# Reassigning PSUM banks for the router logits and the expert loop's gather and transpose stages, with the matching PE waits

A Trainium2 kernel in raw Bass, reviewed for correctness before it was run.

## The reference

~~~python
import math
import jax
import jax.numpy as jnp
from jax import lax
import numpy as np
D_MODEL = 1024
BATCH = 1
SEQ = 256
DEPTH = 1
DEC_BATCH = 1
DEC_SEQ = 32
PAST_LEN = 256
CHUNK = 64
HEAD_DIM = 64
ATTN_SCALE = HEAD_DIM ** -0.5
A_HEADS = 4
A_WIDTH = A_HEADS * HEAD_DIM
A_PREV_CHUNKS = 8
A_REACH = A_PREV_CHUNKS * CHUNK
A_REL_CLIP = 128
B_HEADS = 8
B_KV_HEADS = 2
B_GROUP = B_HEADS // B_KV_HEADS
B_WIDTH = B_HEADS * HEAD_DIM
B_KV_WIDTH = B_KV_HEADS * HEAD_DIM
B_WINDOW = 128
B_PREV_CHUNKS = B_WINDOW // CHUNK
T5_BUCKETS = 32
T5_MAX_DISTANCE = 128
C_CH = D_MODEL // 4
CONV_W = 31
MIX_WIDTH = A_WIDTH + B_WIDTH + C_CH
IN_PROJ_WIDTH = 3 * A_WIDTH + B_WIDTH + 2 * B_KV_WIDTH + 2 * C_CH
SPLIT_POINTS = (A_WIDTH, 2 * A_WIDTH, 3 * A_WIDTH, 3 * A_WIDTH + B_WIDTH,
                3 * A_WIDTH + B_WIDTH + B_KV_WIDTH, 3 * A_WIDTH + B_WIDTH + 2 * B_KV_WIDTH)
N_EXPERTS = 32
TOP_K = 4
D_FF = D_MODEL
SWIGLU_LIMIT = 7.0
SWIGLU_ALPHA = 1.702
EXPERT_BLOCK = 128
DEEPNORM_ALPHA = (2 * DEPTH) ** 0.25
DEEPNORM_BETA = (8 * DEPTH) ** -0.25
LN_EPS = 1e-5
NEG_INF = -1e30
kernel_name = 'hybrid_streaming_encoder_step'
def layer_norm(x, g, b):
    xf = x.astype(jnp.float32)
    mu = jnp.mean(xf, axis=-1, keepdims=True)
    var = jnp.mean(jnp.square(xf - mu), axis=-1, keepdims=True)
    y = (xf - mu) * lax.rsqrt(var + LN_EPS) * g.astype(jnp.float32) + b.astype(jnp.float32)
    return y.astype(x.dtype)
def chunk_band(x, n_prev):
    b, t = x.shape[:2]
    nc = t // CHUNK
    xc = x.reshape(b, nc, CHUNK, *x.shape[2:])
    xp = jnp.concatenate([jnp.zeros((b, n_prev, CHUNK) + x.shape[2:], x.dtype), xc], axis=1)
    idx = np.arange(nc)[:, None] + np.arange(n_prev + 1)[None, :]
    return xp[:, idx].reshape(b, nc, (n_prev + 1) * CHUNK, *x.shape[2:])
def band_valid(nc, n_prev):
    return (np.arange(nc)[:, None] - n_prev + np.arange((n_prev + 1) * CHUNK)[None, :] // CHUNK) >= 0
def band_rel(n_prev):
    return np.arange((n_prev + 1) * CHUNK)[None, :] - n_prev * CHUNK - np.arange(CHUNK)[:, None]
def cache_rel(n_cache, s):
    return np.concatenate([np.arange(n_cache) - n_cache, np.arange(s)])[None, :] - np.arange(s)[:, None]
def clipped_rel_bias(rel, table):
    idx = np.clip(rel, -A_REL_CLIP, A_REL_CLIP) + A_REL_CLIP
    return jnp.moveaxis(table[idx].astype(jnp.float32), -1, 0)
def t5_bucket(rel):
    nb = T5_BUCKETS // 2
    max_exact = nb // 2
    n = np.abs(rel)
    nf = np.maximum(n, 1).astype(np.float32)
    large = max_exact + (np.log(nf / max_exact) / math.log(T5_MAX_DISTANCE / max_exact)
                         * (nb - max_exact)).astype(np.int32)
    large = np.minimum(large, nb - 1)
    return np.where(rel > 0, nb, 0) + np.where(n < max_exact, n, large)
def t5_rel_bias(rel, table):
    return jnp.moveaxis(table[t5_bucket(rel)].astype(jnp.float32), -1, 0)
def sink_softmax(logits, sink):
    m = jnp.maximum(jnp.max(logits, axis=-1, keepdims=True), sink)
    e = jnp.exp(logits - m)
    return e / (jnp.sum(e, axis=-1, keepdims=True) + jnp.exp(sink - m))
def glu(g):
    a, gate = jnp.split(g, 2, axis=-1)
    return a * jax.nn.sigmoid(gate)
def project_heads(h, w_in):
    b, t = h.shape[:2]
    qa, ka, va, qb, kb, vb, g = jnp.split(h @ w_in, list(SPLIT_POINTS), axis=-1)
    heads = lambda a, n: a.reshape(b, t, n, HEAD_DIM)
    return (heads(qa, A_HEADS), heads(ka, A_HEADS), heads(va, A_HEADS),
            heads(qb, B_HEADS), heads(kb, B_KV_HEADS), heads(vb, B_KV_HEADS), glu(g))
def band_attention_a_prompt(q, k, v, table):
    b, t = q.shape[:2]
    nc = t // CHUNK
    qc = q.reshape(b, nc, CHUNK, A_HEADS, HEAD_DIM)
    kb, vb = chunk_band(k, A_PREV_CHUNKS), chunk_band(v, A_PREV_CHUNKS)
    logits = jnp.einsum('bcqhd,bckhd->bhcqk', qc, kb).astype(jnp.float32) * ATTN_SCALE
    logits = logits + clipped_rel_bias(band_rel(A_PREV_CHUNKS), table)[None, :, None]
    logits = jnp.where(band_valid(nc, A_PREV_CHUNKS)[None, None, :, None, :], logits, NEG_INF)
    p = jax.nn.softmax(logits, axis=-1).astype(v.dtype)
    return jnp.einsum('bhcqk,bckhd->bcqhd', p, vb).reshape(b, t, A_WIDTH)
def band_attention_a_sample(q, k_all, v_all, n_cache, table):
    b, s = q.shape[:2]
    logits = jnp.einsum('bqhd,bkhd->bhqk', q, k_all).astype(jnp.float32) * ATTN_SCALE
    logits = logits + clipped_rel_bias(cache_rel(n_cache, s), table)[None]
    p = jax.nn.softmax(logits, axis=-1).astype(v_all.dtype)
    return jnp.einsum('bhqk,bkhd->bqhd', p, v_all).reshape(b, s, A_WIDTH)
def window_attention_b_prompt(q, k, v, table, sinks):
    b, t = q.shape[:2]
    nc = t // CHUNK
    qc = q.reshape(b, nc, CHUNK, B_KV_HEADS, B_GROUP, HEAD_DIM)
    kb, vb = chunk_band(k, B_PREV_CHUNKS), chunk_band(v, B_PREV_CHUNKS)
    logits = jnp.einsum('bcqngd,bcknd->bngcqk', qc, kb).astype(jnp.float32) * ATTN_SCALE
    bias = t5_rel_bias(band_rel(B_PREV_CHUNKS), table).reshape(B_KV_HEADS, B_GROUP, CHUNK, -1)
    logits = logits + bias[None, :, :, None]
    logits = jnp.where(band_valid(nc, B_PREV_CHUNKS)[None, None, None, :, None, :], logits, NEG_INF)
    sink = sinks.astype(jnp.float32).reshape(B_KV_HEADS, B_GROUP)[None, :, :, None, None, None]
    p = sink_softmax(logits, sink).astype(v.dtype)
    return jnp.einsum('bngcqk,bcknd->bcqngd', p, vb).reshape(b, t, B_WIDTH)
def window_attention_b_sample(q, k_all, v_all, n_cache, table, sinks):
    b, s = q.shape[:2]
    qg = q.reshape(b, s, B_KV_HEADS, B_GROUP, HEAD_DIM)
    logits = jnp.einsum('bqngd,bknd->bngqk', qg, k_all).astype(jnp.float32) * ATTN_SCALE
    bias = t5_rel_bias(cache_rel(n_cache, s), table).reshape(B_KV_HEADS, B_GROUP, s, -1)
    logits = logits + bias[None]
    sink = sinks.astype(jnp.float32).reshape(B_KV_HEADS, B_GROUP)[None, :, :, None, None]
    p = sink_softmax(logits, sink).astype(v_all.dtype)
    return jnp.einsum('bngqk,bknd->bqngd', p, v_all).reshape(b, s, B_WIDTH)
def conv_module_tail(u_ext, conv_w, conv_b, ln_g, ln_b):
    y = lax.conv_general_dilated(u_ext, conv_w[:, None, :].astype(u_ext.dtype), window_strides=(1,),
                                 padding='VALID', dimension_numbers=('NWC', 'WIO', 'NWC'),
                                 feature_group_count=C_CH)
    return jax.nn.silu(layer_norm(y + conv_b, ln_g, ln_b))
def mixer_prompt(h, w_in, w_out, rel_a, t5_table, sinks, conv_w, conv_b, cln_g, cln_b):
    b, t = h.shape[:2]
    qa, ka, va, qb, kb, vb, u = project_heads(h, w_in)
    oa = band_attention_a_prompt(qa, ka, va, rel_a)
    ob = window_attention_b_prompt(qb, kb, vb, t5_table, sinks)
    u_ext = jnp.concatenate([jnp.zeros((b, CONV_W - 1, C_CH), u.dtype), u], axis=1)
    oc = conv_module_tail(u_ext, conv_w, conv_b, cln_g, cln_b)
    out = jnp.concatenate([oa, ob, oc], axis=-1) @ w_out
    na, nb = min(A_REACH, t), min(B_WINDOW, t)
    state = (ka[:, t - na:], va[:, t - na:], kb[:, t - nb:], vb[:, t - nb:], u_ext[:, -(CONV_W - 1):])
    return out, state
def mixer_sample(h, ca_k, ca_v, cb_k, cb_v, conv_state,
                 w_in, w_out, rel_a, t5_table, sinks, conv_w, conv_b, cln_g, cln_b):
    qa, ka, va, qb, kb, vb, u = project_heads(h, w_in)
    na, nb = ca_k.shape[1], cb_k.shape[1]
    ka_all = jnp.concatenate([ca_k, ka], axis=1)
    va_all = jnp.concatenate([ca_v, va], axis=1)
    kb_all = jnp.concatenate([cb_k, kb], axis=1)
    vb_all = jnp.concatenate([cb_v, vb], axis=1)
    oa = band_attention_a_sample(qa, ka_all, va_all, na, rel_a)
    ob = window_attention_b_sample(qb, kb_all, vb_all, nb, t5_table, sinks)
    u_ext = jnp.concatenate([conv_state, u], axis=1)
    oc = conv_module_tail(u_ext, conv_w, conv_b, cln_g, cln_b)
    out = jnp.concatenate([oa, ob, oc], axis=-1) @ w_out
    state = (ka_all[:, -na:], va_all[:, -na:], kb_all[:, -nb:], vb_all[:, -nb:], u_ext[:, -(CONV_W - 1):])
    return out, state
def moe_ffn(h, w_router, b_router, w_e_in, b_e_in, w_e_out, b_e_out):
    b, t, d = h.shape
    n_tok = b * t
    n_assign = n_tok * TOP_K
    tok = h.reshape(n_tok, d)
    logits = (tok @ w_router).astype(jnp.float32) + b_router.astype(jnp.float32)
    top_val, top_idx = lax.top_k(logits, TOP_K)
    gate = jax.nn.softmax(top_val, axis=-1)
    flat_e = top_idx.reshape(n_assign)
    order = jnp.argsort(flat_e)
    sorted_e = flat_e[order]
    counts = jnp.bincount(flat_e, length=N_EXPERTS)
    padded = (counts + EXPERT_BLOCK - 1) // EXPERT_BLOCK * EXPERT_BLOCK
    pad_end = jnp.cumsum(padded)
    pad_start = pad_end - padded
    grp_start = jnp.cumsum(counts) - counts
    slot_sorted = pad_start[sorted_e] + jnp.arange(n_assign) - grp_start[sorted_e]
    slot = jnp.zeros((n_assign,), jnp.int32).at[order].set(slot_sorted.astype(jnp.int32))
    n_blocks = -(-n_assign // EXPERT_BLOCK) + N_EXPERTS
    rows = jnp.zeros((n_blocks * EXPERT_BLOCK, d), tok.dtype).at[slot].set(jnp.repeat(tok, TOP_K, axis=0))
    block_e = jnp.minimum(jnp.searchsorted(pad_end, jnp.arange(n_blocks) * EXPERT_BLOCK, side='right'),
                          N_EXPERTS - 1)
    def expert_block(args):
        xb, e = args
        hid = xb @ w_e_in[e] + b_e_in[e]
        x_glu, x_lin = jnp.split(hid, 2, axis=-1)
        x_glu = jnp.minimum(x_glu, SWIGLU_LIMIT)
        x_lin = jnp.clip(x_lin, -SWIGLU_LIMIT, SWIGLU_LIMIT)
        act = x_glu * jax.nn.sigmoid(SWIGLU_ALPHA * x_glu) * (x_lin + 1.0)
        return act @ w_e_out[e] + b_e_out[e]
    out_rows = lax.map(expert_block, (rows.reshape(n_blocks, EXPERT_BLOCK, d), block_e))
    picked = out_rows.reshape(n_blocks * EXPERT_BLOCK, d)[slot].reshape(n_tok, TOP_K, d)
    y = jnp.einsum('nk,nkd->nd', gate.astype(picked.dtype), picked)
    return y.reshape(b, t, d)
def trunk_layer(x, c, mixer, w_ada, b_ada, ln_g, ln_b, w_router, b_router, w_e_in, b_e_in, w_e_out, b_e_out):
    mod = jax.nn.silu(c) @ w_ada + b_ada
    sh1, sc1, g1, sh2, sc2, g2 = jnp.split(mod[:, None, :], 6, axis=-1)
    mix, state = mixer(x * (1.0 + sc1) + sh1)
    x = layer_norm(DEEPNORM_ALPHA * x + g1 * mix, ln_g[0], ln_b[0])
    ffn = moe_ffn(x * (1.0 + sc2) + sh2, w_router, b_router, w_e_in, b_e_in, w_e_out, b_e_out)
    x = layer_norm(DEEPNORM_ALPHA * x + g2 * ffn, ln_g[1], ln_b[1])
    return x, state
def setup_inputs(seed: int = 0) -> dict:
    key = jax.random.key(seed)
    ks = jax.random.split(key, 32)
    f32 = jnp.float32
    def normal(k, shape, scale):
        return jax.random.normal(k, shape, f32) * scale
    a_cache = min(A_REACH, PAST_LEN)
    b_cache = min(B_WINDOW, PAST_LEN)
    return {
        'x_prompt': normal(ks[0], (BATCH, SEQ, D_MODEL), 1.0),
        'x_sample': normal(ks[1], (DEC_BATCH, DEC_SEQ, D_MODEL), 1.0),
        'cache_a_k': normal(ks[2], (DEPTH, DEC_BATCH, a_cache, A_HEADS, HEAD_DIM), 1.0),
        'cache_a_v': normal(ks[3], (DEPTH, DEC_BATCH, a_cache, A_HEADS, HEAD_DIM), 1.0),
        'cache_b_k': normal(ks[4], (DEPTH, DEC_BATCH, b_cache, B_KV_HEADS, HEAD_DIM), 1.0),
        'cache_b_v': normal(ks[5], (DEPTH, DEC_BATCH, b_cache, B_KV_HEADS, HEAD_DIM), 1.0),
        'state_conv': normal(ks[6], (DEPTH, DEC_BATCH, CONV_W - 1, C_CH), 0.5),
        'c_prompt': normal(ks[7], (BATCH, D_MODEL), 1.0),
        'c_sample': normal(ks[8], (DEC_BATCH, D_MODEL), 1.0),
        'w_in': normal(ks[9], (DEPTH, D_MODEL, IN_PROJ_WIDTH), D_MODEL ** -0.5),
        'w_out': normal(ks[10], (DEPTH, MIX_WIDTH, D_MODEL), MIX_WIDTH ** -0.5 * DEEPNORM_BETA),
        'rel_bias_a': normal(ks[11], (DEPTH, 2 * A_REL_CLIP + 1, A_HEADS), 0.1),
        't5_bias': normal(ks[12], (T5_BUCKETS, B_HEADS), 0.1),
        'sinks': normal(ks[13], (DEPTH, B_HEADS), 0.5),
        'conv_w': normal(ks[14], (DEPTH, CONV_W, C_CH), CONV_W ** -0.5),
        'conv_b': normal(ks[15], (DEPTH, C_CH), 0.02),
        'conv_ln_g': 1.0 + normal(ks[16], (DEPTH, C_CH), 0.05),
        'conv_ln_b': normal(ks[17], (DEPTH, C_CH), 0.02),
        'w_ada': normal(ks[18], (DEPTH, D_MODEL, 6 * D_MODEL), 0.5 * D_MODEL ** -0.5),
        'b_ada': normal(ks[19], (DEPTH, 6 * D_MODEL), 0.02),
        'ln_g': 1.0 + normal(ks[20], (DEPTH, 2, D_MODEL), 0.05),
        'ln_b': normal(ks[21], (DEPTH, 2, D_MODEL), 0.02),
        'w_router': normal(ks[22], (DEPTH, D_MODEL, N_EXPERTS), D_MODEL ** -0.5),
        'b_router': normal(ks[23], (DEPTH, N_EXPERTS), 0.01),
        'w_e_in': normal(ks[24], (DEPTH, N_EXPERTS, D_MODEL, 2 * D_FF), D_MODEL ** -0.5),
        'b_e_in': normal(ks[25], (DEPTH, N_EXPERTS, 2 * D_FF), 0.02),
        'w_e_out': normal(ks[26], (DEPTH, N_EXPERTS, D_FF, D_MODEL), D_FF ** -0.5 * DEEPNORM_BETA),
        'b_e_out': normal(ks[27], (DEPTH, N_EXPERTS, D_MODEL), 0.02),
    }
def reference(x_prompt, x_sample, cache_a_k, cache_a_v, cache_b_k, cache_b_v, state_conv,
              c_prompt, c_sample, w_in, w_out, rel_bias_a, t5_bias, sinks, conv_w, conv_b,
              conv_ln_g, conv_ln_b, w_ada, b_ada, ln_g, ln_b, w_router, b_router,
              w_e_in, b_e_in, w_e_out, b_e_out):
    xp, xs = x_prompt, x_sample
    states_p, states_s = [], []
    for l in range(DEPTH):
        mix_w = (w_in[l], w_out[l], rel_bias_a[l], t5_bias, sinks[l],
                 conv_w[l], conv_b[l], conv_ln_g[l], conv_ln_b[l])
        ffn_w = (w_ada[l], b_ada[l], ln_g[l], ln_b[l], w_router[l], b_router[l],
                 w_e_in[l], b_e_in[l], w_e_out[l], b_e_out[l])
        xp, sp = trunk_layer(xp, c_prompt, lambda h: mixer_prompt(h, *mix_w), *ffn_w)
        xs, ss = trunk_layer(
            xs, c_sample,
            lambda h: mixer_sample(h, cache_a_k[l], cache_a_v[l], cache_b_k[l], cache_b_v[l],
                                   state_conv[l], *mix_w),
            *ffn_w)
        states_p.append(sp)
        states_s.append(ss)
    a_k_p, a_v_p, b_k_p, b_v_p, conv_p = (jnp.stack(z) for z in zip(*states_p))
    a_k_s, a_v_s, b_k_s, b_v_s, conv_s = (jnp.stack(z) for z in zip(*states_s))
    return (xp, xs, a_k_p, a_v_p, b_k_p, b_v_p, conv_p, a_k_s, a_v_s, b_k_s, b_v_s, conv_s)
_drawn_inputs = setup_inputs
def setup_inputs(seed=0):
    import zlib
    import numpy as np
    out = dict(_drawn_inputs(seed))
    spreads = {}
    factors = {'rel_bias_a': 47.662,
     't5_bias': 38.113,
     'sinks': 64.0,
     'conv_b': 8.0,
     'conv_ln_g': 8.0,
     'conv_ln_b': 48.296,
     'b_router': 32.351,
     'b_e_in': 29.338,
     'b_e_out': 21.685}
    for name, (base, spread) in spreads.items():
        noise = np.random.default_rng([zlib.crc32(name.encode()), seed]).standard_normal(out[name].shape)
        drawn = base * np.exp(spread * noise) if base else spread * noise
        out[name] = jnp.asarray(drawn.astype(out[name].dtype))
    for name, factor in factors.items():
        out[name] = (out[name] * factor).astype(out[name].dtype)
    return out
~~~

## The kernel before

This version failed with a data race:

~~~text
PsumBankConflict: PSUM bank conflict (core 0): DVE READ(bank1) and the earlier PE WRITE(bank1) both use PSUM bank 1, partitions 0-31, and nothing orders them: the earlier instruction is PE instruction #542 and engine DVE is only synchronized with PE instructions through #534. Two engines may not access one 2048-byte PSUM bank within the same 32-partition quadrant at the same time, reads included and whether or not their bytes overlap (here partitions 0-127 on PE and 0-127 on DVE): the bank is one single-ported RAM per partition and the hardware does not arbitrate. On trn2 the NEFF runs to completion and NRT reports TRAINIUM_NC_ERROR_TYPE_PSUM_COLLISION (NRT_EXEC_COMPLETED_WITH_ERR, code 1004), a colliding read can return corrupted data and a colliding Activation or DVE write is mostly dropped; measured for every pairing of a PE write, an Activation read or write and a DVE read or write in one block, clean across quadrants and across banks. Order the two with a semaphore wait, or put them on different banks. (neuron-cc's scheduler fences such pairs, in a pass concourse does not run; Tile serializes the accesses to each PSUM bank.)
Prior Instruction I-2634 :  PE Matmult out=[dt.float32@bank1_set+32:[[512, 128], [1, 32]]] in=[dt.float32@wr_set+224:[[256, 128], [1, 32]], dt.float32@mt_set+2144:[[4096, 128], [1, 128]]] start_tensor_calc=False stop_tensor_calc=True tile_size=(128, 128) tile_position=(0, 0)  update:S[lg_done]++1
[cut]
~~~

Parts that the change does not touch are left out, as marked.

~~~python
import math
from contextlib import ExitStack
import numpy as np
import concourse.bass as bass
from concourse import mybir
F32 = mybir.dt.float32
BF16 = mybir.dt.bfloat16
I32 = mybir.dt.int32
ALU = mybir.AluOpType
ACT = mybir.ActivationFunctionType
AX_X = mybir.AxisListType.X
P = 128
D = 1024
DK = D // P
SEQ, DEC, PAST = 256, 32, 256
NTOK = SEQ + DEC
TS = [128, 128, 32]
T0 = [0, 128, 256]
GROUP = [0, 0, 1]
CHUNK = 64
HD = 64
SCALE = HD ** -0.5
AH, BH = 4, 8
A_CLIP = 128
BCACHE = 128
SA_K, SB_K = PAST + DEC, BCACHE + DEC
T5_BUCKETS, T5_MAX = 32, 128
C_CH = 256
CONV_W = 31
PADW = CONV_W - 1
U_S = PADW + SEQ
U_LEN = U_S + PADW + DEC
Y_LEN = U_LEN - PADW
NE, TOPK = 32, 4
SLOTS = 64
LIMIT = 7.0
SW_ALPHA = 1.702
ALPHA = 2 ** 0.25
EPS = 1e-5
NEG = -1e30
EXT = 512
# ... lines 42 to 53 left out
def hybrid_streaming_encoder_step(nc, x_prompt, x_sample, cache_a_k, cache_a_v, cache_b_k, cache_b_v, state_conv,
# ... lines 55 to 60 left out
    with ExitStack() as ctx:
        def sb(name, shape, dt=F32):
            return ctx.enter_context(nc.sbuf_tensor(name, shape, dt))
        def sem(name):
            return ctx.enter_context(nc.semaphore(name))
# ... lines 66 to 69 left out
        XY = sb("xy", [P, 3, D])
        HB = sb("hb", [P, 3584])
        B3 = sb("b3", [96, 3 * D], BF16)
        MT = sb("mt", [P, 4096])
# ... lines 74 to 164 left out
        bank = [ctx.enter_context(nc.psum_tensor(f"bank{j}", [P, 512], F32)) for j in range(8)]
# ... lines 166 to 204 left out
        ATT = [("A", t, j) for t in range(2) for j in range(2)] + [("B", t, i) for t in range(2) for i in range(4)] \
            + [("SA", 2, 0), ("SB", 2, 0), ("SB", 2, 1)]
        NATT = len(ATT)
        PROJ = ["gg0", "ga0", "gg1", "ga1", "k0", "k1", "q0", "q1", "qb0", "qb1", "qb2", "qb3", "kb"]
        PIECE = {"g": 0, "k": 1, "q": 1, "qb": 2, "kb": 3}
        QK_AT = {"q0": 0, "q1": 1, "k0": 2, "k1": 3, "qb0": 4, "qb1": 5, "qb2": 6, "qb3": 7, "kb": 8}
        NPROJ = len(PROJ) + 3
        W_K, W_VA, W_QB, W_KB, W_VB, W_G = 256, 512, 768, 1280, 1408, 1536
        J_CS, J_KA, J_KB = 0, 1, 2
        J_H = 3
        J_Y = J_H + 6
        J_KT = J_Y + 2
        J_U = J_KT + 3
        J_Z = J_U + 1
        J_H2 = J_Z + 2
        N_OUT = 4 + 4 + 4 + 3
# ... lines 221 to 233 left out
        def _(sp):
# ... lines 235 to 315 left out
            for t in range(3):
                sp.dma_start(x1_fin[0:TS[t], t, :], x1_dram[T0[t]:T0[t] + TS[t], :]).then_inc(ld["final"], 16)
            sp.dma_start(g2b[:, 0, :], mod_dram[0:1, 5 * D:6 * D].to_broadcast([P, D])).then_inc(ld["final"], 16)
            sp.dma_start(g2b[0:32, 1, :], mod_dram[1:2, 5 * D:6 * D].to_broadcast([32, D])).then_inc(ld["final"], 16)
# ... lines 320 to 387 left out
        def _(eng):
# ... lines 389 to 416 left out
            eng.dma_start(vb_c, cache_b_v[0, 0].rearrange("p h d -> p (h d)")).then_inc(ld["v"], 16)
            eng.dma_start(wr[:, :, :], w_router[0].rearrange("(k p) e -> p k e", p=P)).then_inc(ld["wr"], 16)
            eng.dma_start(brb[:, :], b_router[0:1, :].to_broadcast([P, NE])).then_inc(ld["wr"], 16)
            for src, dst, n in ((cache_a_k, o_ak_s, PAST), (cache_a_v, o_av_s, PAST), (cache_b_k, o_bk_s, BCACHE), (cache_b_v, o_bv_s, BCACHE)):
                eng.dma_start(dst[0, 0, 0:n - DEC].rearrange("p h d -> p (h d)"), src[0, 0, DEC:n].rearrange("p h d -> p (h d)"))\
# ... lines 422 to 450 left out
            for n, name in enumerate(PROJ + ["v0", "v1", "v2"]):
# ... lines 452 to 455 left out
                elif name[:2] == "ga":
                    c = int(name[2])
                    link(a.activation(uext[:, c, PADW:U_S], ps[:, 0:SEQ], ACT.Copy))
                    ins = a.activation(uext[:, c, U_S + PADW:U_LEN], ps[:, SEQ:NTOK], ACT.Copy)
                elif name[0] == "v":
                    t = int(name[1])
                    ins = a.activation(vtok[0:TS[t], t, :], ps[0:TS[t], 0:384], ACT.Copy)
                else:
                    scale = SCALE if name[0] == "q" else 1.0
                    ins = a.activation(qkT[:, QK_AT[name], :], ps[:, 0:NTOK], ACT.Copy, scale=scale)
                ins.then_inc(proj_used, 1)
            eng.wait_ge(conv_var, 1)
# ... lines 468 to 500 left out
            def copy_pT(s):
# ... lines 502 to 506 left out
                if t < 2:
                    w = 2 * P * (t + 1)
                    a.activation(pT[:, 0:w], bank[6][:, 0:w], ACT.Copy).then_inc(pT_copied, 1)
                else:
                    w = nk // P * P
                    link(a.activation(pT[:, 0:w], bank[6][:, 0:w], ACT.Copy))
                    a.activation(pT[0:32, w:w + P], bank[6][0:32, w:w + P], ACT.Copy).then_inc(pT_copied, 1)
            exps(0)
            for s in range(NATT):
# ... lines 516 to 520 left out
            for t in range(3):
# ... lines 522 to 524 left out
                eng.wait_ge(x1_ready, t + 1)
                eng.dma_start(x1_dram[T0[t]:T0[t] + n, :], XY[0:n, t, :]).then_inc(ld["x1s"], 16)
                for j in range(2):
                    eng.wait_ge(h2T_done, 2 * t + j + 1)
                    a.activation(hT[:, 4 * j:4 * j + 4, T0[t]:T0[t] + n],
                                 bank[2 + j][:, :].rearrange("p (k t) -> p k t", k=4)[:, :, 0:n], ACT.Copy).then_inc(h2T_copied, 1)
                first = hb[0:n, t, 0, :] if t < 2 else hb_s[0:32, :]
                a.activation(first, h2row[0:n, :], ACT.Copy).then_inc(part1, 1)
                eng.wait_ge(res1, t + 1)
                if t < 2:
                    a.activation(hb[:, t, 1, :], h2row, ACT.Copy).then_inc(part2, 1)
                else:
                    link(a.activation(hb_s[32:64, :], h2row[0:32, :], ACT.Copy))
                    a.activation(hb_mid, h2row[0:32, :], ACT.Copy).then_inc(part2, 1)
                eng.wait_ge(res2, t + 1)
                third = hb[0:n, t, 2, :] if t < 2 else hb_s[64:96, :]
                a.activation(third, h2row[0:n, :], ACT.Copy).then_inc(part3, 1)
            for t in range(3):
                n = TS[t]
                eng.wait_ge(top_done, t + 1)
                a.activation(gate[0:n, t, :], lg[0:n, t, :], ACT.Exp, bias=rs[0:n, t:t + 1]).then_inc(gexp_done, 1)
            eng.wait_ge(cum_ready, 1)
            for name in ("xT_a", "xT_b", "sig", "gT_copied", "aT_a", "aT_b"):
                eng.sem_inc(m[name], 1)
            def moe(p, lo, hi):
                with eng.Fori(lo, hi) as n:
                    n1 = eng.snap(n + 1)
                    n2 = eng.snap(n + 2)
                    eng.wait_ge(m["gath_a"], n2)
                    eng.wait_ge(m["L"], n1)
                    a.activation(xT[:, 0:256], bank[0][:, 0:256], ACT.Copy).then_inc(m["xT_a"], 1)
                    eng.wait_ge(m["gath_b"], n2)
                    a.activation(xT[:, 256:512], bank[0][:, 256:512], ACT.Copy).then_inc(m["xT_b"], 1)
                    eng.wait_ge(m["glu"], n2)
                    eng.wait_ge(m["act"], n1)
                    a.activation(gsig, glu, ACT.Sigmoid, scale=SW_ALPHA).then_inc(m["sig"], 1)
                    eng.wait_ge(m["gT"], n2)
                    a.activation(gpickT[:, :], bank[5][:, 0:NTOK], ACT.Copy).then_inc(m["gT_copied"], 1)
                    eng.wait_ge(m["T_a"], n2)
                    eng.wait_ge(m["S2"], n1)
                    a.activation(aT[:, 0:256], bank[3][:, 0:256], ACT.Copy).then_inc(m["aT_a"], 1)
                    eng.wait_ge(m["T_b"], n2)
                    a.activation(aT[:, 256:512], bank[3][:, 256:512], ACT.Copy).then_inc(m["aT_b"], 1)
                    eng.wait_ge(m["S2"], n2)
                    a.activation(outb, bank[4][:, :], ACT.Copy).then_inc(m["out"], 1)
            with eng.Fori(0, NE // 2) as i:
                for p in range(2):
                    moe(p, *block_range(eng, i, p))
            for t in range(3):
                n = TS[t]
                eng.wait_ge(fin_var, t + 1)
                a.activation(rstd[0:n, :], bnmv[0:n, 1:2], ACT.Sqrt).then_inc(fin_std, 1)
        @block.vector
        def _(dve):
            v = nc.vector
            count = [0]
            def link(ins):
                count[0] += 1
                ins.then_inc(dve_chain, 1)
                dve.wait_ge(dve_chain, count[0])
            v.memset(modr[:, :, :], 0.0)
            link(v.memset(cstat[:, :, :], 1.0))
            link(v.memset(rank[:, :, :], -1.0))
            link(v.memset(gate[:, :, :], 0.0))
            link(v.memset(maskf[:, :, :], 0.0))
            link(v.memset(cumf[:, :], 0.0))
            dve.wait_ge(csig_done, 1)
# ... lines 592 to 603 left out
            def add_mod(pair):
# ... lines 605 to 609 left out
                for j in range(2):
                    r = slice(32 * j, 32 * j + 2)
                    ins = v.scalar_tensor_tensor(out=modr[r, pair % 2, :], in0=bank[pair % 2][r, :], scalar=one,
                                                 in1=bada[r, pair % 2, :], op0=ALU.add, op1=ALU.add)
                    if j == 0:
                        link(ins)
# ... lines 616 to 620 left out
            for t in range(3):
                for j in range(2):
                    ps = used(J_H + 2 * t + j)
                    for q in range(4):
                        k = 4 * j + q
                        ins = v.tensor_scalar(hT[:, k, T0[t]:T0[t] + TS[t]], ps[:, P * q:P * q + TS[t]],
                                              modc[:, 1, GROUP[t], k:k + 1], modc[:, 0, GROUP[t], k:k + 1], ALU.mult, ALU.add)
                        if q < 3:
                            link(ins)
# ... lines 630 to 637 left out
            for c in range(2):
                link(v.tensor_scalar(yconv[:, c, :], uext[:, c, 0:Y_LEN], cwT[:, c, 0:1], cbc[:, c:c + 1], ALU.mult, ALU.add))
                for w in range(1, CONV_W):
                    link(v.scalar_tensor_tensor(out=yconv[:, c, :], in0=uext[:, c, w:w + Y_LEN], scalar=cwT[:, c, w:w + 1],
                                                in1=yconv[:, c, :], op0=ALU.mult, op1=ALU.add))
            dve.sem_inc(conv_done, 1)
            dve.wait_ge(ld["cln"], 32)
            psy = [bank[2 + J_Y % 2][:, 0:256], bank[2 + J_Y % 2][:, 256:512], bank[2 + (J_Y + 1) % 2][:, 0:256]]
            for t in range(3):
# ... lines 647 to 649 left out
                link(v.bn_aggr(cstat[0:n, t, :], bnst[0:n, 0, :]))
            v.tensor_scalar(cstat[:, :, 1], cstat[:, :, 1], EPS, None, ALU.add).then_inc(conv_var, 1)
            dve.wait_ge(conv_std, 1)
            link(v.reciprocal(cstd[:, :], cstd[:, :]))
# ... lines 654 to 662 left out
            for t in range(3):
                n = TS[t]
                link(v.tensor_tensor(zrow[0:n, t, :], zrow[0:n, t, :], clg[0:n, :], ALU.mult))
                ins = v.tensor_tensor(zrow[0:n, t, :], zrow[0:n, t, :], clb[0:n, :], ALU.add)
                if t < 2:
                    link(ins)
# ... lines 669 to 683 left out
            pv = ps[:, :].rearrange("p (t c n) -> p t c n", t=2, c=2)
            link(v.tensor_copy(hT[:, 6:8, 0:P], pv[:, 0]))
            v.tensor_copy(hT[:, 6:8, P:2 * P], pv[:, 1]).then_inc(tr_used, 1)
            ps = used(J_Z + 1)
            v.tensor_copy(hT[:, 6:8, SEQ:NTOK], ps[:, 0:64].rearrange("p (c n) -> p c n", c=2)).then_inc(tr_used, 1)
            link(v.tensor_copy(kT_s[:, :, PAST:SA_K], qkT[:, 2:4, SEQ:NTOK]))
            v.tensor_copy(kbT_s[:, BCACHE:SB_K], qkT[:, 8, SEQ:NTOK]).then_inc(keys_ready, 1)
# ... lines 691 to 709 left out
            def normalise(s):
# ... lines 711 to 718 left out
                if kind in ("B", "SB"):
                    link(v.tensor_tensor(es, es, esink[:, s % 2, 0:nh], ALU.add))
                link(v.reciprocal(rinv[:, 0:nh], es))
                for h in range(nh):
                    v.tensor_scalar(pr[:, h, 0:nk], pr[:, h, 0:nk], rinv[:, h:h + 1], None, ALU.mult).then_inc(prob_done, 1)
            def copy_o(s):
                kind, t, j = ATT[s]
                dve.wait_ge(o_done, s + 1)
                if t < 2:
                    ins = v.tensor_copy(hT[:, (0 if kind == "A" else 2) + j, T0[t]:T0[t] + P], bank[7][:, 0:P])
                elif kind == "SA":
                    ins = v.tensor_copy(hT[:, 0:2, SEQ:NTOK], bank[7][:, 0:64].rearrange("p (j q) -> p j q", j=2))
                else:
                    r = slice(64 * j, 64 * j + 64)
                    ins = v.tensor_copy(hT[r, 2:6, SEQ:NTOK], bank[7][r, 0:P].rearrange("p (i q) -> p i q", i=4))
                ins.then_inc(o_copied, 1)
            maxima(0)
# ... lines 736 to 744 left out
            def norm_rows(rows, gain, shift, t, var, std, n):
                for j in range(2):
                    link(v.bn_stats(bnst[0:n, j, :], rows[:, 512 * j:512 * (j + 1)]))
                link(v.bn_aggr(bnmv[0:n, :], bnst[0:n, :, :]))
                link(v.tensor_scalar(bnmv[0:n, 1:2], bnmv[0:n, 1:2], EPS, None, ALU.add))
                dve.sem_inc(var, 1)
                dve.wait_ge(std, t + 1)
                link(v.reciprocal(rstd[0:n, :], rstd[0:n, :]))
                link(v.tensor_scalar(rows, rows, bnmv[0:n, 0:1], rstd[0:n, :], ALU.subtract, ALU.mult))
                link(v.tensor_tensor(rows, rows, gain[0:n, :], ALU.mult))
                return v.tensor_tensor(rows, rows, shift[0:n, :], ALU.add)
            dve.wait_ge(ld["brow"], 8 * 16)
            for t in range(3):
                n, g = TS[t], GROUP[t]
                rows = XY[0:n, t, :]
                dve.wait_ge(op_done, t + 1)
                if t >= 1:
                    dve.wait_ge(part3, t)
                for j in range(2):
                    ps = bank[4 + 2 * t + j][:, :] if t < 2 else bank[0][32 * j:32 * j + 32, :]
                    link(v.tensor_tensor(h2row[0:n, 512 * j:512 * (j + 1)], ps[0:n, :] if t < 2 else ps,
                                         g1b[0:n, g, 512 * j:512 * (j + 1)], ALU.mult))
                link(v.scalar_tensor_tensor(out=rows, in0=rows, scalar=ALPHA, in1=h2row[0:n, :], op0=ALU.mult, op1=ALU.add))
                norm_rows(rows, lng, lnb, t, ln_var, ln_std, n).then_inc(x1_ready, 1)
                dve.wait_ge(x1_ready, t + 1)
                link(v.tensor_tensor(h2row[0:n, :], rows, sc2b[0:n, g, :], ALU.mult))
                v.tensor_tensor(h2row[0:n, :], h2row[0:n, :], sh2b[0:n, g, :], ALU.add).then_inc(h2_ready, 1)
            dve.wait_ge(ld["wr"], 32)
            for t in range(3):
                n = TS[t]
                dve.wait_ge(lg_done, t + 1)
                L = lg[0:n, t, :]
                link(v.tensor_tensor(L, bank[1][0:n, 0:NE] if t == 0 else bank[1][0:n, NE * t:NE * (t + 1)], brb[0:n, :], ALU.add))
                link(v.max(top8[0:n, :], L))
                v.tensor_scalar(rs[0:n, t:t + 1], top8[0:n, 0:1], -1.0, None, ALU.mult).then_inc(top_done, 1)
                above, tied, order, tmp = (rt[0:n, j, :] for j in range(4))
                link(v.tensor_scalar(above, L, top8[0:n, 3:4], None, ALU.is_gt))
                link(v.tensor_scalar(tied, L, top8[0:n, 3:4], None, ALU.is_equal))
                link(v.tensor_reduce(rs[0:n, 3:4], above, AX_X, ALU.add))
                link(v.tensor_tensor_scan(order, tied, tied, 0.0, ALU.add, ALU.max))
                link(v.tensor_scalar(order, order, rs[0:n, 3:4], float(TOPK), ALU.add, ALU.is_le))
                link(v.tensor_tensor(tied, tied, order, ALU.mult))
                link(v.tensor_tensor(maskf[0:n, t, :], above, tied, ALU.add))
                v.tensor_copy(maskb[0:n, t, :], maskf[0:n, t, :]).then_inc(mask_done, 1)
                dve.wait_ge(gexp_done, t + 1)
                link(v.tensor_tensor(gate[0:n, t, :], gate[0:n, t, :], maskf[0:n, t, :], ALU.mult))
                link(v.tensor_reduce(rs[0:n, 3:4], gate[0:n, t, :], AX_X, ALU.add))
                link(v.reciprocal(rs[0:n, 3:4], rs[0:n, 3:4]))
                link(v.tensor_scalar(gate[0:n, t, :], gate[0:n, t, :], rs[0:n, 3:4], None, ALU.mult))
            dve.wait_ge(rank_done, 1)
            for t in range(3):
                n = TS[t]
                link(v.scalar_tensor_tensor(out=rank[0:n, t, :], in0=bank[1][0:n, 128 + NE * t:128 + NE * (t + 1)], scalar=1.0,
                                            in1=maskf[0:n, t, :], op0=ALU.add, op1=ALU.mult))
                link(v.tensor_scalar(rank[0:n, t, :], rank[0:n, t, :], -1.0, None, ALU.add))
            for j in (1, 2):
                link(v.tensor_copy(rank[32 * j:32 * j + 32, 2, :], rank[0:32, 2, :]))
            link(v.tensor_copy(cnt[0:1, 0, :], bank[1][0:1, 256:256 + NE]))
            link(v.tensor_scalar(cnt[0:1, 1, :], cnt[0:1, 0, :], float(SLOTS), 1.0, ALU.is_gt, ALU.add))
            for j in range(2, 5):
                link(v.scalar_tensor_tensor(out=cnt[0:1, 1, :], in0=cnt[0:1, 0, :], scalar=float(SLOTS * j),
                                            in1=cnt[0:1, 1, :], op0=ALU.is_gt, op1=ALU.add))
            link(v.tensor_tensor_scan(cumf[0:1, 3:NE + 3], cnt[0:1, 1, :], cnt[0:1, 1, :], 0.0, ALU.add, ALU.max))
            dve.wait_ge(ld["x1s"], 48)
            link(v.memset(XY[:, :, :], 0.0))
# ... lines 810 to 813 left out
            dve.wait_ge(cum_ready, 1)
            for name in ("pick", "glu", "gs", "y01", "lin", "act", "y2"):
                dve.sem_inc(m[name], 1)
            dve.sem_inc(m["out"], 1)
            def add_y(t, banks, sem_, val_):
                for h in range(2):
                    ins = v.tensor_tensor(XY[0:TS[t], t, 512 * h:512 * (h + 1)], bank[banks[h]][0:TS[t], :],
                                          XY[0:TS[t], t, 512 * h:512 * (h + 1)], ALU.add)
                return ins
            def moe(p, e, lo, hi):
# ... lines 824 to 827 left out
                dve.wait_ge(m["S2"], free)
                v.tensor_scalar(sel[:, p, :], eye3[:, bass.ds(e, 1)].to_broadcast([96, SLOTS]), 1.0, None, ALU.mult)\
                 .then_inc(sel_ready, 1)
                dve.wait_ge(m["pick"], picked)
# ... lines 832 to 834 left out
                with dve.Fori(lo, hi) as n:
                    n1 = dve.snap(n + 1)
                    n2 = dve.snap(n + 2)
                    at = nc.s_assert_within(dve.snap((n - lo) * (2 * SLOTS)), 0, 4 * 2 * SLOTS, skip_runtime_bounds_check_because="an expert has at most five blocks")
                    dve.wait_ge(cur_ready, e2)
                    dve.wait_ge(m["gath_b"], n1)
                    dve.wait_ge(m["gT"], n1)
                    for t in range(3):
                        r = TS[t] if t < 2 else 96
                        v.tensor_scalar(pick[0:r, t, :], iota[0:r, bass.ds(at, SLOTS)], rkc[0:r, t, :], None, ALU.is_equal)
                    for t in range(3):
                        ins = v.tensor_scalar(gpick[0:TS[t], t, :], iota[0:TS[t], bass.ds(at, 2 * SLOTS)], rkc[0:TS[t], t, :],
                                              gtc[0:TS[t], t, :], ALU.is_equal, ALU.mult)
                    ins.then_inc(m["pick"], 1)
                    dve.wait_ge(m["G"], n2)
                    dve.wait_ge(m["gs"], n1)
                    v.tensor_scalar(glu, bank[1][:, :], LIMIT, None, ALU.min).then_inc(m["glu"], 1)
                    dve.wait_ge(m["sig"], n2)
                    v.tensor_tensor(gsig, gsig, glu, ALU.mult).then_inc(m["gs"], 1)
                    dve.wait_ge(m["c01"], n2)
                    dve.wait_ge(m["y01"], n1)
                    add_y(0, (3, 4), None, None)
                    add_y(1, (5, 0), None, None).then_inc(m["y01"], 1)
                    dve.wait_ge(m["L"], n2)
                    dve.wait_ge(m["act"], n1)
                    v.tensor_scalar(lin, bank[2][:, :], LIMIT, -LIMIT, ALU.min, ALU.max).then_inc(m["lin"], 1)
                    dve.wait_ge(m["lin"], n2)
                    dve.wait_ge(m["T_b"], n1)
                    v.scalar_tensor_tensor(out=act, in0=lin, scalar=1.0, in1=gsig, op0=ALU.add, op1=ALU.mult)\
                     .then_inc(m["act"], 1)
                    dve.wait_ge(m["c2"], n2)
                    dve.wait_ge(m["y2"], n1)
                    add_y(2, (6, 7), None, None).then_inc(m["y2"], 1)
            with dve.Fori(0, NE // 2) as i:
# ... lines 869 to 878 left out
            for t in range(3):
# ... lines 880 to 882 left out
                link(v.tensor_tensor(XY[0:n, t, :], XY[0:n, t, :], g2b[0:n, g, :], ALU.mult))
                link(v.scalar_tensor_tensor(out=rows, in0=rows, scalar=ALPHA, in1=XY[0:n, t, :], op0=ALU.mult, op1=ALU.add))
                norm_rows(rows, lng2, lnb2, t, fin_var, fin_std, n).then_inc(fin_ready, 1)
        @block.tensor
        def _(pe):
            mm = nc.tensor.matmul
            def job(j):
                if j >= 2:
# ... lines 891 to 905 left out
            ps = job(J_KB)
            nc.tensor.transpose(ps[:, 0:P], kb_c, ident[:, :]).then_inc(tr_done, 1)
            def ada(u):
                pair, half = divmod(u, 2)
# ... lines 910 to 987 left out
            for c in range(2):
                ins = nc.tensor.transpose(ps[:, 32 * c:32 * c + 32], zrow[0:32, 2, P * c:P * (c + 1)], ident[0:32, 0:32])
            ins.then_inc(tr_done, 1)
            def logits(s):
# ... lines 992 to 996 left out
                if t < 2:
                    for h in range(2):
                        out = logit_bank(s, h)[:, 0:nk]
                        head = 2 * j + h if kind == "A" else 4 * h + j
                        bias = (bias_a if kind == "A" else bias_b)[:, head, 256 - nk:256]
                        mm(out, anti[:, :], bias, start=True, stop=False)
                        r = slice(64 * h, 64 * h + 64)
                        q, k = (j, 2 + j) if kind == "A" else (4 + j, 8)
                        ins = mm(out, qkT[r, q, P * t:P * (t + 1)], qkT[r, k, 0:nk], start=False, stop=True)
                else:
                    mm(ps[:, 0:nk], anti32[:, :], bias_sa if kind == "SA" else bias_sb[:, j, :], start=True, stop=False,
                       skip_group_check=True)
                    for h in range(4):
# ... lines 1010 to 1012 left out
                        else:
                            r = slice(64 * j, 64 * j + 64)
                            q, keys = qkT[r, 4 + h, SEQ:NTOK], kbT_s[r, :]
                        ins = mm(ps[32 * h:32 * h + 32, 0:nk], q, keys, start=False, stop=True, skip_group_check=True)
                ins.then_inc(log_done, 1)
            def transpose_p(s):
# ... lines 1019 to 1028 left out
                for h in range(nh):
                    for k in range(0, nk, P):
                        w = min(P, nk - k)
                        ins = nc.tensor.transpose(bank[6][0:w, at:at + P], pr[:, h, k:k + w], ident[:, :])
                        at += P
                ins.then_inc(pT_done, 1)
            def values(s):
# ... lines 1036 to 1042 left out
                if t < 2:
                    for h in range(2):
                        c = 64 * (2 * j + h) if kind == "A" else 256 + 64 * h
                        for k in range(nt):
                            ins = mm(ps[64 * h:64 * h + 64, 0:P], vtok[:, k, c:c + 64], pT[:, P * (nt * h + k):P * (nt * h + k + 1)],
                                     start=(k == 0), stop=(k == nt - 1))
                elif kind == "SA":
                    for h in range(4):
                        for k in range(3):
                            vals = va_c[:, k, 64 * h:64 * h + 64] if k < 2 else vtok[0:32, 2, 64 * h:64 * h + 64]
                            w = P if k < 2 else 32
                            ins = mm(ps[64 * (h % 2):64 * (h % 2) + 64, 32 * (h // 2):32 * (h // 2) + 32], vals,
                                     pT[0:w, P * k + 32 * h:P * k + 32 * h + 32], start=(k == 0), stop=(k == 2))
                else:
                    for k in range(2):
                        vals = vb_c[:, 64 * j:64 * j + 64] if k == 0 else vtok[0:32, 2, 256 + 64 * j:256 + 64 * j + 64]
                        w = P if k == 0 else 32
                        ins = mm(ps[64 * j:64 * j + 64, 0:P], vals, pT[0:w, P * k:P * (k + 1)], start=(k == 0), stop=(k == 1))
                ins.then_inc(o_done, 1)
            pe.wait_ge(ld["toep"], 10 * 16)
# ... lines 1063 to 1077 left out
            for t in range(2):
                for j in range(2):
                    for k in range(DK):
                        ins = mm(bank[4 + 2 * t + j][:, :], hT[:, k, P * t:P * (t + 1)], w2v[:, k, 512 * j:512 * (j + 1)],
                                 start=(k == 0), stop=(k == DK - 1))
                ins.then_inc(op_done, 1)
            for k in range(DK):
                for j in range(2):
                    ins = mm(bank[0][32 * j:32 * j + 32, :], hT[:, k, SEQ:NTOK], w2v[:, k, 512 * j:512 * (j + 1)],
                             start=(k == 0), stop=(k == DK - 1))
            ins.then_inc(op_done, 1)
            pe.wait_ge(ld["wr"], 32)
            for t in range(3):
                n = TS[t]
                pe.wait_ge(h2_ready, t + 1)
                for j in range(2):
                    if t >= 1:
                        pe.wait_ge(h2T_copied, 2 * t + j - 1)
                    for q in range(4):
                        k = 4 * j + q
                        ins = nc.tensor.transpose(bank[2 + j][:, P * q:P * q + n], h2row[0:n, P * k:P * (k + 1)], ident[0:n, 0:n])
                    ins.then_inc(h2T_done, 1)
                pe.wait_ge(h2T_copied, 2 * t + 2)
                for k in range(DK):
                    ins = mm(bank[1][0:n, NE * t:NE * (t + 1)], hT[:, k, T0[t]:T0[t] + n], wr[:, k, :], start=(k == 0), stop=(k == DK - 1))
                ins.then_inc(lg_done, 1)
            pe.wait_ge(mask_done, 3)
            for t in range(3):
                n = TS[t]
                out = bank[1][0:n, 128 + NE * t:128 + NE * (t + 1)]
                for b in range(t):
                    mm(out, ones[:, 0:n], maskb[:, b, :], start=(b == 0), stop=False)
                mm(out, upper[0:n, 0:n], maskb[0:n, t, :], start=(t == 0), stop=True)
            for t in range(3):
                ins = mm(bank[1][0:1, 256:256 + NE], ones[0:TS[t], 0:1], maskb[0:TS[t], t, :], start=(t == 0), stop=(t == 2))
            ins.then_inc(rank_done, 1)
            pe.wait_ge(cum_ready, 1)
            pe.wait_ge(b3_done, 1)
            for name in ("gath_a", "gath_b", "G", "c01", "L", "c2", "gT", "T_a", "T_b", "S2"):
                pe.sem_inc(m[name], 1)
            tiles = ((0, (3, 4)), (1, (5, 0)), (2, (6, 7)))
            def combine(t, banks):
                for h in range(2):
                    ins = mm(bank[banks[h]][0:TS[t], :], gpickT[64 * h:64 * h + 64, T0[t]:T0[t] + TS[t]], outb[64 * h:64 * h + 64, :],
                             start=True, stop=True)
                return ins
            def moe(p, i, lo, hi):
                e1 = pe.snap(2 * i + (p + 1))
                w1 = pe.snap(64 * i + 64)
                w2 = pe.snap(64 * i + 32 * (p + 1))
                w1t, w2t = w1v[p], w2v
                with pe.Fori(lo, hi) as n:
                    n1 = pe.snap(n + 1)
                    n2 = pe.snap(n + 2)
                    pe.wait_ge(m["y01"], n1)
                    pe.wait_ge(m["pick"], n2)
                    for k in range(DK):
                        out = bank[0][:, SLOTS * k:SLOTS * (k + 1)]
                        for t in range(2):
                            for j in range(3):
                                mm(out, hb[:, t, j, P * k:P * (k + 1)], pick[:, t, :], start=(t == 0 and j == 0), stop=False)
                        ins = mm(out, hb_s[0:96, P * k:P * (k + 1)], pick[0:96, 2, :], start=False, stop=True)
                        if k == 3:
                            ins.then_inc(m["gath_a"], 1)
                    ins.then_inc(m["gath_b"], 1)
                    def up(bk, first, done):
                        for h in range(2):
                            mm(bank[bk][64 * h:64 * h + 64, :], sel[:, p, :], B3[:, first + 512 * h:first + 512 * (h + 1)],
                               start=True, stop=False)
                        for k in range(DK):
                            if bk == 1 and k == 0:
                                pe.wait_ge(m["xT_a"], n2)
                                pe.wait_ge(ld_w1[p], w1)
                            if bk == 1 and k == 4:
                                pe.wait_ge(m["xT_b"], n2)
                            for h in range(2):
                                ins = mm(bank[bk][64 * h:64 * h + 64, :], xT[:, SLOTS * k:SLOTS * (k + 1)],
                                         w1t[:, k, first + 512 * h:first + 512 * (h + 1)], start=False, stop=(k == DK - 1))
                        ins.then_inc(m[done], 1)
                    pe.wait_ge(sel_ready, e1)
                    pe.wait_ge(m["glu"], n1)
                    up(1, 0, "G")
                    pe.wait_ge(m["out"], n1)
                    pe.wait_ge(m["gT_copied"], n1)
                    pe.wait_ge(m["aT_b"], n1)
                    pe.wait_ge(m["y2"], n1)
                    combine(*tiles[0])
                    combine(*tiles[1]).then_inc(m["c01"], 1)
                    pe.wait_ge(m["lin"], n1)
                    up(2, D, "L")
                    combine(*tiles[2]).then_inc(m["c2"], 1)
                    pe.wait_ge(m["y01"], n2)
                    for t in range(3):
                        ins = nc.tensor.transpose(bank[5][:, T0[t]:T0[t] + TS[t]], gpick[0:TS[t], t, :], ident[0:TS[t], 0:TS[t]])
                    ins.then_inc(m["gT"], 1)
                    pe.wait_ge(m["act"], n2)
                    for j in range(4):
                        ins = nc.tensor.transpose(bank[3][:, P * j:P * (j + 1)], act[:, P * j:P * (j + 1)], ident[:, :])
                        if j == 1:
                            ins.then_inc(m["T_a"], 1)
                    ins.then_inc(m["T_b"], 1)
                    for h in range(2):
                        mm(bank[4][64 * h:64 * h + 64, :], sel[:, p, :], B3[:, 2 * D + 512 * h:2 * D + 512 * (h + 1)],
                           start=True, stop=False)
                    for j in range(4):
                        if j == 0:
                            pe.wait_ge(m["aT_a"], n2)
                            pe.wait_ge(ld_w2, w2)
                        if j == 2:
                            pe.wait_ge(m["aT_b"], n2)
                        for k in (j, 4 + j):
                            for h in range(2):
                                ins = mm(bank[4][64 * h:64 * h + 64, :], aT[:, P * j + SLOTS * (k // 4):P * j + SLOTS * (k // 4) + SLOTS],
                                         w2t[:, k, 512 * h:512 * (h + 1)], start=False, stop=(j == 3 and k == 7))
                    ins.then_inc(m["S2"], 1)
            with pe.Fori(0, NE // 2) as i:
                for p in range(2):
                    moe(p, i, *block_range(pe, i, p))
            total = pe.snap(pe.value_load(cum[0:1, NE + 2:NE + 3], min_val=32, max_val=160) + 1, min_val=33, max_val=161)
            pe.wait_ge(m["out"], total)
            pe.wait_ge(m["gT_copied"], total)
            pe.wait_ge(m["y2"], total)
            for t, banks in tiles:
                combine(t, banks).then_inc(fin_c, 1)
_OUTS = [(1, SEQ, D), (1, DEC, D), (1, 1, 256, AH, HD), (1, 1, 256, AH, HD), (1, 1, 128, 2, HD), (1, 1, 128, 2, HD),
         (1, 1, PADW, C_CH), (1, 1, 256, AH, HD), (1, 1, 256, AH, HD), (1, 1, 128, 2, HD), (1, 1, 128, 2, HD), (1, 1, PADW, C_CH)]
def kernel(x_prompt, x_sample, cache_a_k, cache_a_v, cache_b_k, cache_b_v, state_conv, c_prompt, c_sample, w_in, w_out,
# ... lines 1205 to 1216 left out
    for name, a in ins.items():
        a = _np.ascontiguousarray(a)
        arrays[f"in_{name}"] = a
        args.append(nc.dram_tensor(f"in_{name}", a.shape, mybir.dt.from_np(a.dtype), kind="ExternalInput").ap())
    for i, shape in enumerate(_OUTS):
        args.append(nc.dram_tensor(f"out_{i}", shape, F32, kind="ExternalOutput").ap())
    args.append(nc.dram_tensor("mod_rows", (2, 6 * D), F32, kind="Internal").ap())
    args.append(nc.dram_tensor("ext_rows", (AH + BH, EXT), F32, kind="Internal").ap())
    args.append(nc.dram_tensor("x1_rows", (NTOK, D), F32, kind="Internal").ap())
# ... lines 1226 to 1229 left out
~~~

## The change

The router logits of the three token tiles move to banks 1, 6 and 7, so DVE can read one tile's logits while PE computes the next. In the expert loop the token gather is split between banks 0 and 2, and the activation transpose between banks 3 and 1. ACT can then evacuate the first half while PE fills the second half in another bank. The `lin` wait moves ahead of the second gather half, and an `aT_b` wait now guards bank 1 before the gate projection.

~~~diff
--- before.py
+++ after.py
@@ -553,9 +553,9 @@
                     eng.wait_ge(m["gath_a"], n2)
                     eng.wait_ge(m["L"], n1)
                     a.activation(xT[:, 0:256], bank[0][:, 0:256], ACT.Copy).then_inc(m["xT_a"], 1)
                     eng.wait_ge(m["gath_b"], n2)
-                    a.activation(xT[:, 256:512], bank[0][:, 256:512], ACT.Copy).then_inc(m["xT_b"], 1)
+                    a.activation(xT[:, 256:512], bank[2][:, 0:256], ACT.Copy).then_inc(m["xT_b"], 1)
                     eng.wait_ge(m["glu"], n2)
                     eng.wait_ge(m["act"], n1)
                     a.activation(gsig, glu, ACT.Sigmoid, scale=SW_ALPHA).then_inc(m["sig"], 1)
                     eng.wait_ge(m["gT"], n2)
@@ -563,9 +563,9 @@
                     eng.wait_ge(m["T_a"], n2)
                     eng.wait_ge(m["S2"], n1)
                     a.activation(aT[:, 0:256], bank[3][:, 0:256], ACT.Copy).then_inc(m["aT_a"], 1)
                     eng.wait_ge(m["T_b"], n2)
-                    a.activation(aT[:, 256:512], bank[3][:, 256:512], ACT.Copy).then_inc(m["aT_b"], 1)
+                    a.activation(aT[:, 256:512], bank[1][:, 0:256], ACT.Copy).then_inc(m["aT_b"], 1)
                     eng.wait_ge(m["S2"], n2)
                     a.activation(outb, bank[4][:, :], ACT.Copy).then_inc(m["out"], 1)
             with eng.Fori(0, NE // 2) as i:
                 for p in range(2):
@@ -773,9 +773,9 @@
             for t in range(3):
                 n = TS[t]
                 dve.wait_ge(lg_done, t + 1)
                 L = lg[0:n, t, :]
-                link(v.tensor_tensor(L, bank[1][0:n, 0:NE] if t == 0 else bank[1][0:n, NE * t:NE * (t + 1)], brb[0:n, :], ALU.add))
+                link(v.tensor_tensor(L, bank[(1, 6, 7)[t]][0:n, 0:NE], brb[0:n, :], ALU.add))
                 link(v.max(top8[0:n, :], L))
                 v.tensor_scalar(rs[0:n, t:t + 1], top8[0:n, 0:1], -1.0, None, ALU.mult).then_inc(top_done, 1)
                 above, tied, order, tmp = (rt[0:n, j, :] for j in range(4))
                 link(v.tensor_scalar(above, L, top8[0:n, 3:4], None, ALU.is_gt))
@@ -1098,9 +1098,9 @@
                         ins = nc.tensor.transpose(bank[2 + j][:, P * q:P * q + n], h2row[0:n, P * k:P * (k + 1)], ident[0:n, 0:n])
                     ins.then_inc(h2T_done, 1)
                 pe.wait_ge(h2T_copied, 2 * t + 2)
                 for k in range(DK):
-                    ins = mm(bank[1][0:n, NE * t:NE * (t + 1)], hT[:, k, T0[t]:T0[t] + n], wr[:, k, :], start=(k == 0), stop=(k == DK - 1))
+                    ins = mm(bank[(1, 6, 7)[t]][0:n, 0:NE], hT[:, k, T0[t]:T0[t] + n], wr[:, k, :], start=(k == 0), stop=(k == DK - 1))
                 ins.then_inc(lg_done, 1)
             pe.wait_ge(mask_done, 3)
             for t in range(3):
                 n = TS[t]
@@ -1131,9 +1131,11 @@
                     n2 = pe.snap(n + 2)
                     pe.wait_ge(m["y01"], n1)
                     pe.wait_ge(m["pick"], n2)
                     for k in range(DK):
-                        out = bank[0][:, SLOTS * k:SLOTS * (k + 1)]
+                        if k == 4:
+                            pe.wait_ge(m["lin"], n1)
+                        out = bank[0 if k < 4 else 2][:, SLOTS * (k % 4):SLOTS * (k % 4 + 1)]
                         for t in range(2):
                             for j in range(3):
                                 mm(out, hb[:, t, j, P * k:P * (k + 1)], pick[:, t, :], start=(t == 0 and j == 0), stop=False)
                         ins = mm(out, hb_s[0:96, P * k:P * (k + 1)], pick[0:96, 2, :], start=False, stop=True)
@@ -1154,26 +1156,25 @@
                                 ins = mm(bank[bk][64 * h:64 * h + 64, :], xT[:, SLOTS * k:SLOTS * (k + 1)],
                                          w1t[:, k, first + 512 * h:first + 512 * (h + 1)], start=False, stop=(k == DK - 1))
                         ins.then_inc(m[done], 1)
                     pe.wait_ge(sel_ready, e1)
-                    pe.wait_ge(m["glu"], n1)
+                    pe.wait_ge(m["aT_b"], n1)
                     up(1, 0, "G")
                     pe.wait_ge(m["out"], n1)
                     pe.wait_ge(m["gT_copied"], n1)
                     pe.wait_ge(m["aT_b"], n1)
                     pe.wait_ge(m["y2"], n1)
                     combine(*tiles[0])
                     combine(*tiles[1]).then_inc(m["c01"], 1)
-                    pe.wait_ge(m["lin"], n1)
                     up(2, D, "L")
                     combine(*tiles[2]).then_inc(m["c2"], 1)
                     pe.wait_ge(m["y01"], n2)
                     for t in range(3):
                         ins = nc.tensor.transpose(bank[5][:, T0[t]:T0[t] + TS[t]], gpick[0:TS[t], t, :], ident[0:TS[t], 0:TS[t]])
                     ins.then_inc(m["gT"], 1)
                     pe.wait_ge(m["act"], n2)
                     for j in range(4):
-                        ins = nc.tensor.transpose(bank[3][:, P * j:P * (j + 1)], act[:, P * j:P * (j + 1)], ident[:, :])
+                        ins = nc.tensor.transpose(bank[3 if j < 2 else 1][:, P * (j % 2):P * (j % 2 + 1)], act[:, P * j:P * (j + 1)], ident[:, :])
                         if j == 1:
                             ins.then_inc(m["T_a"], 1)
                     ins.then_inc(m["T_b"], 1)
                     for h in range(2):
~~~

## The check

The check is the build for the chip, then a run in the instruction-level simulator with its race detector on. The run must end, and the outputs must be finite and agree with the reference within bounds. The ways it can end:

A. it passes
B. a data race: two accesses to the same memory (SBUF, PSUM or DRAM) that nothing orders, a PSUM bank conflict among them
C. a semaphore race: a wait that different increments can meet, or an increment or clear that is not ordered with a wait and can change what the wait sees
D. deadlock or hang: instructions wait on each other for ever, whether the build finds the cycle, the simulator stops, or the run times out
E. NaN or inf turns up in an output or on the way
F. wrong values: finite, but they differ from the reference by more than the check allows
G. a read of memory that was never written or still holds another tile's data, or an access out of bounds
H. the build refuses the kernel: no space, an operand or instruction that the hardware rules do not allow, or a check of the builder such as low-precision accumulation
I. the chip stops the program with an error

## The review, before the run

The old fault was DVE reading tile 0's logits in bank 1 while PE wrote tile 1's logits to the same bank. The expert loop had the same pattern in banks 0 and 3, and this change addresses it too.

**Router, banks 1/6/7.** Banks 6 and 7 last held the tile 1 output projection. DVE reads that before the second `h2_ready` increment. PE writes bank 6 after `pe.wait_ge(h2_ready, t + 1)` = 2 and bank 7 after 3. DVE reads each bank after `lg_done` reaches t+1, and PE does not write that bank again until `pe.wait_ge(mask_done, 3)`. Writer and reader use the same tuple `(1, 6, 7)[t]` and columns `0:NE`. The rank and count matmuls in bank 1 come after `mask_done` 3 and are read after `rank_done`. Safe.

**Semaphore counts.** Every `m[...]` starts at 1, and block n raises it to n+2. So `n1` means the previous block is done and `n2` means this one is. The change adds and removes no increments.

**Bank 0.** Gather k=0..3 follows `y01 >= n1`, so DVE has read the previous combine. ACT reads after `gath_a`, when PE has moved to bank 2. The next PE write is `combine(*tiles[1])`, which follows `up(1, ...)` and its `xT_a >= n2` wait. Safe.

**Bank 2.** Gather k=4..7 follows `lin >= n1`, so DVE's earlier read is over. ACT reads `bank[2][:, 0:256]` after `gath_b`. `up(2, D, "L")` writes after PE met `xT_b >= n2` inside `up(1)`. Removing the later `lin` wait loses nothing. For block 0, the earlier ACT reader is covered by `h2T_copied` 6.

**Bank 1, least trust.** It now has two writes and two readers per trip:
- `up(1)` writes, and DVE reads into `glu`.
- Transposes j=2,3 overwrite only after `act >= n2`. DVE's `act` follows its `glu` read in program order and through the `sig` handshake, so that read has ended.
- ACT copies `bank[1][:, 0:256]` after `T_b`.
- The next `up(1)` waits for `aT_b >= n1`, which covers ACT. DVE's `glu` read is covered transitively by the previous block's `act` wait, so dropping the `glu` wait is sound.
- In block 0 the last readers are DVE's rank and count reads, which precede the `pick` increment PE waits for.

**Banks 3, 4, 5.** `y01 >= n2` precedes the gate transpose (bank 5), the activation transpose (bank 3) and the second expert matmul (bank 4). The combine waits for `out`, `gT_copied` and `aT_b` at n1. PE met `aT_a` in the previous block.

**Banks 6, 7.** `y2 >= n1` guards the next combine. The final combine waits for `out`, `gT_copied` and `y2` at `total`, after all earlier evacuations.

**Deadlock.** `lin` and `aT_b` of block n-1 depend only on PE work already issued in block n-1. For n=0 both are met by the initial increment. No cycle appears.

**Layout.** Gather slice k lands at `SLOTS * (k % 4)`. Bank 2's 256 columns go to `xT[:, 256:512]`, matching `SLOTS*k`. Transposes 2 and 3 land at columns 0 and 128 of bank 1 and go to `aT[:, 256:512]`, matching `P*j`. Every copied column is written. Each gather group stops before the next starts, so the bank-wide clear by `start`, which the Trainium skill's PSUM page describes, harms no open sum.

**SBUF reuse.** `xT` is guarded by `L >= n1`, `aT` by `S2 >= n1`, `act` by `T_b >= n1`, and `pick`/`gpick` by `gath_b` and `gT` at n1. `outb` and `gpickT` are rewritten only after the combine that read them. All of this is unchanged.

**Numerics.** Only the bank placement of the same matmuls changes.

**What stays open.** The earlier run stopped before the expert loop. The omitted lines (weight loads, zeroing of `outb` and `gpickT`, `block_range`, final accumulation) cannot be confirmed here. A leftover race there is the main risk.

A 74%, B 12%, C 3%, D 3%, E 1%, F 4%, G 2%, H 1%, I 0%.

Forecast: A.

## The result

The version passed the check.

## Why

**Router banks.** The earlier run decides this half. The flagged PE write starts at `bank1_set+32`, which is `NE * 1`, and reads `wr_set+224`, which is 32 * 7. It is therefore tile 1, k = 7. The distance from #534 to #542 is eight instructions, matching the eight k trips of that tile: DVE's earlier wait for `part3` 2 already orders it after tile 1's transposes. Beyond that, DVE's read of tile 0 needed only `lg_done` 1, so nothing held tile 1's matmuls back from the same bank.

With `bank[(1, 6, 7)[t]][0:n, 0:NE]` on both engines, no later tile writes a bank still being read. Bank 1 is next written after `pe.wait_ge(mask_done, 3)`. Banks 6 and 7 were read for tile 1's projection before DVE's second `h2_ready`, and PE writes them after `h2_ready` 2 and 3. Changing the tuple on one engine only would have made DVE read the wrong bank. Choosing banks 2 and 3 would have met the `h2row` transposes.

**Gather, banks 0 and 2.** After `gath_a`, PE writes bank 2 while ACT reads bank 0. Bank 0 is next written by `combine(*tiles[1])`, and bank 2 by `up(2, D, "L")`. Both come after `up(1, 0, "G")`, which waits for `xT_a` and `xT_b` at n2. `up` has these waits only under `bk == 1`, and its `sel` matmuls come before them. Running `up(2)` first would therefore have let those matmuls write bank 2 during ACT's copy.

DVE's previous read of bank 2 (`lin`) precedes this block's `pick` in DVE's program, and DVE waits for `lin` at n2 before `act`. PE's `pick` wait at n2 thus already covers it, and the moved `lin` wait restates it.

**Transposes, banks 3 and 1.** Transposes 2 and 3 write bank 1 after `pe.wait_ge(m["act"], n2)`. DVE's `glu` read precedes `act` through the `sig` handshake. ACT's copy of bank 1 ends before `aT_b`, for which PE waits at `j == 2` in the same block. The next `up(1)` is therefore ordered even without the new `aT_b` wait at n1.

The choice of bank matters. Bank 4 receives the `sel` matmuls right after `T_b`, before the `aT_b` wait at n2. Bank 5 may still be under ACT's `gpickT` copy. Either would have been an unordered pair.

**Layout.** Slice k lands at `SLOTS * (k % 4)`, and ACT copies `bank[2][:, 0:256]` to `xT[:, 256:512]`. Leaving the source at 256:512 would have copied an older use of bank 2, giving wrong values.

**Counts.** Each `m[...]` semaphore starts at 1, and block n brings it to n + 2. No increment was added or removed, and the earlier positions of `lin` and `aT_b` depend only on block n - 1, so no cycle arises.

**Not settled.** No run shown flags the expert loop of the old version. Its race there (ACT reading one half of bank 0 or bank 3 while PE wrote the other) is read from the code. Versions without the moved `lin` wait or the new `aT_b` wait were not run. Whether any expert took more than one block in the passing run is not shown.

## On a chip

A run on the chip is not shown. A run on silicon would have to show agreement within the bounds there, which remains open; nothing shown measures this kernel's timing there.

## The review in hindsight

The forecast was right. The deciding step was the walk over bank 1, which named both writers and both readers per trip and closed each pair: DVE's `glu` read by the `act` wait, ACT's copy by `aT_b`. It also checked that banks 6 and 7 were free before the router used them.

One small imprecision concerns which wait carries the order. The review credits the new `aT_b >= n1` wait for ACT's read of bank 1, and `lin >= n1` for DVE's read of bank 2. PE had already waited for the same `aT_b` value at `j == 2` of the previous block, and `pick >= n2` already implies that `lin` of the previous block was done. The review noticed the same kind of earlier wait for `aT_a` but not here. The conclusion is unaffected.

The 12% kept for a race rested on lines left out above and on an expert loop that no earlier run had shown clean, which was reasonable.

## What to carry to other kernels

When one engine reads a PSUM bank while another fills different columns of it, treat the pair as a conflict: the earlier run was stopped over disjoint columns of bank 1. After moving half of a stage to another bank, list that bank's other uses in the whole trip and find the wait between each neighbouring pair, including the first matmul of the next use. Check the column offsets on both engines together, and see whether a wait met earlier already gives the order.
